# A change to a kernel

A Trainium2 kernel in raw Bass. Each change is traced through the code before it is run; then its result is given, and at the end why.

## The inputs

From the reference program:

~~~python
D_MODEL = 1024
BATCH = 1
SEQ = 2048
DEPTH = 1
DEC_BATCH = 8
DEC_SEQ = 8
PAST_LEN = 2048
PAGE_SIZE = 128
HEAD_DIM = 64
MIX_WIDTH = D_MODEL
A_WIDTH = 3 * MIX_WIDTH // 8
A_HEADS = A_WIDTH // HEAD_DIM
B_WIDTH = 3 * MIX_WIDTH // 8
B_HEADS = B_WIDTH // HEAD_DIM
B_KV_HEADS = B_HEADS // 3
B_KV_WIDTH = B_KV_HEADS * HEAD_DIM
C_WIDTH = MIX_WIDTH - A_WIDTH - B_WIDTH
A_PATTERNS = ((128, 1), (512, 4), (2048, 16))
A_MAX_WINDOW = 2048
B_WINDOW = 128
CONV_WIDTH = 3
FF_DIM = 4 * D_MODEL
NUM_BUCKETS = 32
MAX_DISTANCE = 2048
BLOCK = 128
EPS = 1e-6
SCALE = 1.0 / math.sqrt(HEAD_DIM)
_IN_SIZES = (A_WIDTH, A_WIDTH, A_WIDTH, B_WIDTH, B_KV_WIDTH, B_KV_WIDTH, C_WIDTH, C_WIDTH, C_WIDTH)
IN_WIDTH = sum(_IN_SIZES)
IN_SPLITS = tuple(int(s) for s in np.cumsum(_IN_SIZES)[:-1])
kernel_name = 'hybrid_dilated_swa_conv_decoder_step'
_drawn_inputs = setup_inputs
def setup_inputs(seed: int = 0) -> dict:
    key = jax.random.key(seed)
    ks = jax.random.split(key, 20)
    f32 = jnp.float32
    buf_a = min(A_MAX_WINDOW, PAST_LEN)
    buf_b = min(B_WINDOW, PAST_LEN)
    def nrm(k, shape, s=1.0):
        return s * jax.random.normal(k, shape, f32)
    return {
        'x_prompt': nrm(ks[0], (BATCH, SEQ, D_MODEL)),
        'x_sample': nrm(ks[1], (DEC_BATCH, DEC_SEQ, D_MODEL)),
        'cache_a_k': nrm(ks[2], (DEPTH, DEC_BATCH, buf_a, A_HEADS, HEAD_DIM)),
        'cache_a_v': nrm(ks[3], (DEPTH, DEC_BATCH, buf_a, A_HEADS, HEAD_DIM)),
        'cache_b_k': nrm(ks[4], (DEPTH, DEC_BATCH, buf_b, B_KV_HEADS, HEAD_DIM)),
        'cache_b_v': nrm(ks[5], (DEPTH, DEC_BATCH, buf_b, B_KV_HEADS, HEAD_DIM)),
        'state_conv': nrm(ks[6], (DEPTH, DEC_BATCH, CONV_WIDTH - 1, C_WIDTH)),
        'w_in': nrm(ks[7], (DEPTH, D_MODEL, IN_WIDTH), D_MODEL ** -0.5),
        'w_out': nrm(ks[8], (DEPTH, MIX_WIDTH, D_MODEL), MIX_WIDTH ** -0.5),
        'conv_w': nrm(ks[9], (DEPTH, CONV_WIDTH, C_WIDTH), 0.5),
        'b_sinks': nrm(ks[10], (DEPTH, B_HEADS)),
        'rel_bias': nrm(ks[11], (NUM_BUCKETS, A_HEADS + B_HEADS), 0.5),
        'g_mix_pre': 1.0 + nrm(ks[12], (DEPTH, D_MODEL), 0.1),
        'g_mix_post': 1.0 + nrm(ks[13], (DEPTH, D_MODEL), 0.1),
        'w_up': nrm(ks[14], (DEPTH, D_MODEL, FF_DIM), D_MODEL ** -0.5),
        'w_down': nrm(ks[15], (DEPTH, FF_DIM, D_MODEL), FF_DIM ** -0.5),
        'g_mlp_pre': 1.0 + nrm(ks[16], (DEPTH, D_MODEL), 0.1),
        'g_mlp_post': 1.0 + nrm(ks[17], (DEPTH, D_MODEL), 0.1),
    }
def setup_inputs(seed=0):
    import zlib
    import numpy as np
    out = dict(_drawn_inputs(seed))
    spreads = {}
    factors = {}
    for name, (base, spread) in spreads.items():
        noise = np.random.default_rng([zlib.crc32(name.encode()), seed]).standard_normal(out[name].shape)
        drawn = base * np.exp(spread * noise) if base else spread * noise
        out[name] = __import__('jax').numpy.asarray(drawn.astype(out[name].dtype))
    for name, factor in factors.items():
        out[name] = (out[name] * factor).astype(out[name].dtype)
    return out
~~~

## The kernel

This version passes the check below. Parts that the changes do not touch are left out, as marked.

~~~python
from contextlib import ExitStack
import math
import numpy as np
import concourse.bass as bass
from concourse import mybir
F32 = mybir.dt.float32
F32R = mybir.dt.float32r
ALU = mybir.AluOpType
ACT = mybir.ActivationFunctionType
AX = mybir.AxisListType.X
P = 128
D = 1024
SEQ = 2048
DEC_B, DEC_T = 8, 8
DEC = DEC_B * DEC_T
TOK = SEQ + DEC
TILES = SEQ // P
HD = 64
AH, BH, KVH = 6, 6, 2
AW = AH * HD
BW = BH * HD
KVW = KVH * HD
CW = D - AW - BW
PAST = 2048
BWIN = 128
IN_W = 3 * AW + BW + 2 * KVW + 3 * CW
FBLK = IN_W // P
DBLK = D // P
# ... lines 29 to 32 left out
BUCKETS = 32
# ... lines 34 to 38 left out
    engine.nop(nofuse=True)
def f32(ap):
    return ap.bitcast(F32)
class Phase:
# ... lines 43 to 50 left out
    def sb(self, name, shape, dt=F32):
        return self.ctx.enter_context(self.nc.sbuf_tensor(f"{self.name}_{name}", shape, dt))
    def banks(self, name, n):
        return [self.ctx.enter_context(self.nc.psum_tensor(f"{self.name}_{name}{i}", [P, 512], F32)) for i in range(n)]
    def sem(self, name):
        self.semaphores.append(self.nc.alloc_semaphore(f"{self.name}_{name}"))
        return self.semaphores[-1]
    def sems(self, name, n):
        return [self.sem(f"{name}{i}") for i in range(n)]
    def block(self):
        return self.ctx.enter_context(self.nc.Block())
def copy_cache(engine, cache, out, b, pieces, done):
    rows, width = cache.shape[2], cache.shape[3] * cache.shape[4]
    cache, out = (a.rearrange("l b t h e -> (l b) (t h e)") for a in (cache, out))
    frm = cache[:, DEC_T * width:].rearrange("b (x n) -> b x n", x=pieces)
    to = out[:, 0:(rows - DEC_T) * width].rearrange("b (x n) -> b x n", x=pieces)
    engine.dma_start(to[b], frm[b]).then_inc(done, 16)
REACH = PAST + 2 * DEC_T
# ... lines 69 to 72 left out
PART_W = HD + 2
def project(nc, d):
    ORDER = (CC0, CX0, CB0, CC0 + 1, CX0 + 1, CB0 + 1, BK0, BV0, AK0, AK0 + 1, AK0 + 2, AV0, AV0 + 1, AV0 + 2,
             BQ0, BQ0 + 1, BQ0 + 2, AQ0, AQ0 + 1, AQ0 + 2)
# ... lines 77 to 84 stand in the diff
    NCHUNK = len(SOURCES)
# ... lines 86 to 91 stand in the diff
        return ORDER[i] in (AQ0, AQ0 + 1, AQ0 + 2, BQ0, BQ0 + 1, BQ0 + 2)
    def is_key(i):
        return ORDER[i] in (AK0, AK0 + 1, AK0 + 2, BK0)
    def kept(i):
        return is_query(i) or is_key(i)
    def stores_before(i):
        return sum(kept(x) for x in range(i % 2, i, 2))
    def row_chunks(v):
        return ((15, 1), (16, 1)) if v == 0 else ((0, 4), (4, 4), (8, 4), (12, 4), (16, 1))
    def rows_before(v):
        return sum(len(row_chunks(x)) for x in range(v))
    NROWS = rows_before(KV_BLOCKS)
    def kv_col(v):
        return (2 * AW, 2 * AW + KVW, 0, P, 2 * P, AW, AW + P, AW + 2 * P)[v]
    def row_dmas(x):
        v = max(y for y in range(KV_BLOCKS) if rows_before(y) <= x)
        t0, n = row_chunks(v)[x - rows_before(v)]
        return 2 if v == 1 and t0 == 12 else 1
    def rows_out_before(x):
        return 16 * sum(row_dmas(y) for y in range(x % ROWS, x, ROWS))
    with Phase(nc, "pj") as ph:
# ... lines 113 to 121 stand in the diff
        w_hi = ph.sb("w_hi", [P, 2, DBLK, P], F32R)
        w_lo = ph.sb("w_lo", [P, 2, DBLK, P], F32R)
        proj = ph.sb("proj", [P, 2, TOK])
# ... lines 125 to 139 stand in the diff
        ends_rows = rows[0:2 + 2 * DEC_B, 0, 0:CW]
        const_in = ph.sem("const_in")
        gain_in = ph.sem("gain_in")
        table_in = ph.sem("table_in")
        state_in = ph.sem("state_in")
        hot_in = ph.sems("hot_in", 2)
        table_ones = ph.sem("table_ones")
        source_mm = ph.sem("source_mm")
        source_sb = ph.sem("source_sb")
        source_out = ph.sems("source_out", 2)
# ... lines 150 to 162 stand in the diff
        w_in = ph.sems("w_in", 2)
# ... lines 164 to 171 stand in the diff
        rows_out = ph.sems("rows_out", ROWS)
        u_ready = ph.sem("u_ready")
        conv_step = ph.sem("conv_step")
# ... lines 175 to 179 left out
        new_out = ph.sem("new_out")
        xp = d["x_prompt"].rearrange("b (n p) c -> (b n) p c", p=P)
        xs = d["x_sample"].rearrange("b t c -> (b t) c")
        wv = d["w_in"].rearrange("l (k p) (f m) -> (l f) p k m", p=P, m=P)
        hot = {"far_exact": d["c_bucket_a"], "near": d["c_bucket_near"], "far": d["c_bucket_far"]}
        source = {"far_exact": d["source"], "near": d["source_near"], "far": d["source_far"]}
# ... lines 186 to 194 stand in the diff
                engine.wait_ge(u_ready, 1 + (ORDER[b] - CC0))
            elif ORDER[b] in (CX0, CX0 + 1):
                engine.wait_ge(u_ready, 1 + (ORDER[b] - CX0))
            elif ORDER[b] in (CB0, CB0 + 1):
                engine.wait_ge(conv_done, 1 + (ORDER[b] - CB0))
            if KV_FIRST <= b < KV_FIRST + KV_BLOCKS:
# ... lines 201 to 222 stand in the diff
                    s, col = y % ROWS, kv_col(v)
                    sp.wait_ge(rows_ready, y + 1)
                    at = rows[:, s, 0:n * P].rearrange("p (n c) -> p n c", c=P)
                    if t0 == TILES:
                        sp.dma_start(d["kv"][SEQ:, col:col + P], rows[0:DEC, s, 0:P]).then_inc(rows_out[s], 16)
                        continue
                    if v == 0:
                        sp.dma_start(d["o_b_k_p"].rearrange("l b t h e -> (l b t) (h e)"), rows[:, s, 0:P]).then_inc(rows_out[s], 16)
                        continue
                    to = (d["kv"] if v == 1 else (d["o_a_k_p"] if v < 5 else d["o_a_v_p"]).rearrange(
                        "l b t h e -> (l b t) (h e)"))
                    c0 = col if v == 1 else col % AW
# ... lines 235 to 249 stand in the diff
                if 1 <= i <= FBLK and kept(i - 1):
# ... lines 251 to 296 stand in the diff
                    pe.wait_ge(w_lo_ready, i + 1)
# ... lines 298 to 307 stand in the diff
                    pe.matmul(acc[g][:, 0:n], w_hi[:, i % 2, k, :], h_hi[:, k, cols], start=(k == 0), stop=False)
                    pe.matmul(acc[g][:, 0:n], w_hi[:, i % 2, k, :], h_lo[:, k, cols], start=False, stop=False)
                    last = pe.matmul(acc[g][:, 0:n], w_lo[:, i % 2, k, :], h_hi[:, k, cols], start=False, stop=(k == DBLK - 1))
                last.then_inc(acc_ready, 1)
            def turn_rows(v, c):
                y = rows_before(v) + c
# ... lines 314 to 321 stand in the diff
                    pe.wait_ge(ends_copied, 1)
                for j in range(n):
                    t = t0 + j
# ... lines 325 to 334 stand in the diff
            last.then_inc(state_turned, 1)
            def source_chunk(q):
                what, _, n = SOURCES[q]
                m = source_heads(what)
                pe.wait_ge(hot_in[q % 2], 16 * (q // 2 + 1))
# ... lines 340 to 350 stand in the diff
                    if last_tile(g) == t - 1 and g < NG - 1:
# ... lines 352 to 358 stand in the diff
                    product(i, g)
                    v = i - 1 - KV_FIRST
                    if 0 <= v < KV_BLOCKS and g < len(row_chunks(v)):
# ... lines 362 to 367 stand in the diff
        @block.scalar
        def _(act):
            act.dma_start(table[0:BUCKETS, :], d["rel_bias"]).then_inc(table_in, 16)
            act.dma_start(state[0:2 * DEC_B, :], d["state_conv"].rearrange("l b j c -> (l b j) c")).then_inc(state_in, 16)
            act.dma_start(state[2 * DEC_B:, :], d["conv_w"].rearrange("l j c -> (l j) c")).then_inc(state_in, 16)
            def load_hot(q):
                what, c0, n = SOURCES[q]
                if q >= 2:
                    act.wait_ge(source_mm, q - 1)
                act.dma_start(rows[0:BUCKETS + 1, q % 2, 0:n], hot[what][:, c0:c0 + n]).then_inc(hot_in[q % 2], 16)
            def store_source(q):
                what, c0, n = SOURCES[q]
                m = source_heads(what)
# ... lines 381 to 394 stand in the diff
                    z = 2 * t + half
                    act.wait_ge(turned_ready, z + 1)
# ... lines 397 to 413 stand in the diff
                act.wait_ge(rows_turned, y + 1)
                if y < ROWS:
                    act.wait_ge(conv_out, 64)
                else:
                    act.wait_ge(rows_out[y % ROWS], rows_out_before(y))
                m = rows_of(t0)
                nc.scalar.copy(rows[0:m, y % ROWS, 0:n * P], turned[y % 3][0:m, 0:n * P]).then_inc(rows_ready, 1)
# ... lines 421 to 441 stand in the diff
                if ORDER[i - 1] in (CB0, CB0 + 1):
                    c = ORDER[i - 1] - CB0
                    act.wait_ge(conv_done, c + 1)
                    act.dma_start(d["oct"][c], conv).then_inc(conv_out, 16)
                if i == KV_FIRST:
                    act.wait_ge(ends_turned, 1)
                    for s in range(2):
                        act.wait_ge(source_out[s], 16 * (NCHUNK // 2))
                    nc.scalar.copy(ends_rows, turned[0][0:2 + 2 * DEC_B, 0:CW]).then_inc(ends_copied, 1)
                    act.wait_ge(ends_copied, 1)
# ... lines 452 to 459 stand in the diff
            act.wait_ge(conv_out, 64)
# ... lines 461 to 480 stand in the diff
                    z = 2 * t + half
                    dve.wait_ge(hi_ready, z + 1)
                    src = turned[z % 3][:, :].rearrange("p (k m) -> p k m", m=P)
                    at = (slice(None), slice(4 * half, 4 * half + 4), slice(t * P, t * P + n))
                    nc.vector.tensor_tensor(h_lo[at], src[:, :, 0:n], f32(h_hi[at]), ALU.subtract).then_inc(lo_ready, 1)
            def copy_source(q):
# ... lines 487 to 491 left out
                nc.vector.tensor_copy(rows[0:m, 2 + q % 2, 0:n], acc[4 - q % 2][0:m, 0:n]).then_inc(source_sb, 1)
            def split_lo(i):
                dve.wait_ge(w_hi_ready, i + 1)
                nc.vector.tensor_tensor(w_lo[:, i % 2, :, :], w[:, i % 2, :, :], f32(w_hi[:, i % 2, :, :]),
# ... lines 496 to 513 stand in the diff
                c = ORDER[i] - CX0
                cc, cx = proj[:, (i - 1) % 2, :], proj[:, i % 2, :]
                whole(i)
                if c == 0:
                    dve.wait_ge(turned_ready, 2 * XT)
# ... lines 519 to 524 left out
                nc.vector.tensor_tensor(u[:, 2:], cc[:, 0:SEQ], cx[:, 0:SEQ], ALU.mult).then_inc(conv_step, 1)
                nc.vector.tensor_tensor(u_dec[:, :, 2:], by_batch(cc[:, SEQ:]), by_batch(cx[:, SEQ:]), ALU.mult).then_inc(u_ready, 1)
                dve.wait_ge(u_ready, c + 1)
                dve.wait_ge(conv_step, steps + 3)
                nc.vector.tensor_copy(ends[:, c, 0:2], u[:, SEQ:]).then_inc(ends_ready, 1)
                nc.vector.tensor_copy(ends[:, c, 2:].rearrange("p (b j) -> p b j", j=2), u_dec[:, :, DEC_T:]).then_inc(ends_ready, 1)
                for j in range(3):
                    if j:
                        dve.wait_ge(conv_step, steps + 3 + 2 * j)
                    for to, frm in ((conv[:, 0:SEQ], u[:, j:j + SEQ]), (by_batch(conv[:, SEQ:]), u_dec[:, :, j:j + DEC_T])):
                        if j == 0:
                            nc.vector.tensor_scalar(to, frm, taps[:, c, j:j + 1], None, ALU.mult).then_inc(conv_step, 1)
                        else:
                            nc.vector.scalar_tensor_tensor(to, frm, taps[:, c, j:j + 1], to, ALU.mult, ALU.add).then_inc(conv_step, 1)
            def gate(i):
                c = ORDER[i] - CB0
# ... lines 541 to 559 stand in the diff
                if ORDER[i] in (CB0, CB0 + 1):
                    gate(i)
def bucket_rows(distance, window_counts):
# ... lines 563 to 566 left out
    rows = np.zeros((BUCKETS + 1, len(distance)), np.float32)
    count = window_counts(distance)
    seen = count > 0
    rows[bucket[seen], np.nonzero(seen)[0]] = 1.0
    rows[BUCKETS] = np.where(seen, np.log(np.maximum(count, 1).astype(np.float32)), np.float32(MASKED))
    return rows
def a_counts(distance):
    return sum(((distance >= 0) & (distance <= w) & (distance % s == 0)).astype(np.int32)
               for w, s in ((128, 1), (512, 4), (2048, 16)))
def far_counts(distance):
    return sum(((distance >= 0) & (distance <= w) & (distance % s == 0)).astype(np.int32) for w, s in ((512, 4), (2048, 16)))
def b_counts(distance):
    return ((distance >= 0) & (distance <= BWIN)).astype(np.int32)
def attend(nc, d, keep, early):
# ... lines 581 to 583 left out
    GROUPS, RES = 4, 4
    VW = HD + 1
# ... lines 586 to 603 left out
        at = r * GROUPS * P
# ... lines 605 to 622 left out
    RAW = 3
# ... lines 624 to 630 left out
    with Phase(nc, "at") as ph:
        ident = keep.ident
# ... lines 633 to 653 left out
        ones_ready = ph.sem("ones_ready")
        raw_in = ph.sems("raw_in", RAW)
        raw_used = ph.sem("raw_used")
        far_ready = ph.sem("far_ready")
        start_in = ph.sems("start_in", len(PIECES))
        hi_ready = ph.sem("hi_ready")
        near_in = ph.sems("near_in", 2)
        far_in = ph.sems("far_in", 2)
        bias_near_in = ph.sems("bias_near_in", 2)
        bias_far_in = ph.sems("bias_far_in", 2)
# ... lines 664 to 666 left out
        turned = ph.sem("turned")
# ... lines 668 to 670 left out
        stored = ph.sems("stored", STAGES)
        cache_out = ph.sem("cache_out")
        pt_rows = d["pt"].rearrange("f p t -> (f p) t")
        PW = 3 * AH * (VW + 1)
        block = ph.block()
        @block.sync
        def _(sp):
            def load_raw(x, piece=0):
# ... lines 679 to 686 left out
                for half in range(2):
                    to = raw[half * HD:(half + 1) * HD, x % RAW, :]
                    if x < 2:
                        c = PIECES[x + 2 * piece][1]
                        sp.dma_start(to[:, c], pt_rows[row:row + HD, c]).then_inc(start_in[x + 2 * piece], 16)
                    else:
                        sp.dma_start(to, pt_rows[row:row + HD, 0:SEQ]).then_inc(raw_in[x % RAW], 16)
# ... lines 694 to 698 left out
                    frm = bass.AP(d["kv"].tensor, 2 * AW + KVW + h * HD, [[D, P], [P * D, TILES], [1, HD]])
# ... lines 700 to 716 left out
            def store(j):
# ... lines 718 to 720 left out
                if what == "near":
                    to = bass.AP(d["part"].tensor, at, [[PW, P], [P * PW, TILES], [1, VW + 1]])
                    sp.dma_start(to, stage[:, j % STAGES, :, :]).then_inc(stored[j % STAGES], 16)
                else:
                    for g in range(GROUPS):
                        to = bass.AP(d["part"].tensor, g * 4 * P * PW + at, [[RES * PW, P], [PW, RES], [1, VW + 1]])
                        sp.dma_start(to, stage[:, j % STAGES, 4 * g:4 * g + 4, :]).then_inc(stored[j % STAGES], 16)
# ... lines 728 to 738 left out
            sp.dma_start(ident[:], d["c_ident"]).then_inc(keep.ident_in, 16)
# ... lines 740 to 767 left out
        def _(pool):
            nc.gpsimd.memset(v_near[:, :, :, HD:VW], 1.0).then_inc(ones_ready, 1)
            nc.gpsimd.memset(v_far[:, :, :, HD:VW], 1.0).then_inc(ones_ready, 1)
# ... lines 771 to 810 left out
        def _(pe):
# ... lines 812 to 836 left out
            def turn(n):
                tiles = UNITS[n][1]
                pe.wait_ge(exped, n + 1)
                if n >= T_BANKS:
                    pe.wait_ge(t_copied, n - T_BANKS + 1)
                for c in range(0, sum(tile["n"] for tile in tiles), P):
                    last = pe.transpose(turn_ps[n % T_BANKS][:, c:c + P], prob[:, n % PROBS, c:c + P], ident[:])
                last.then_inc(turned, 1)
# ... lines 845 to 865 left out
            pe.wait_ge(ones_ready, 2)
# ... lines 867 to 953 left out
PROMPT_TILES = 4
# ... lines 955 to 960 left out
        self.ident = ph.sb("ident", [P, P])
# ... lines 962 to 1007 left out
def load_conv(engine, d, m, g, j, t0, n):
    to = m.mixed(g)[:, j, AW + BW:AW + BW + 2 * n].rearrange("p (c t) -> p c t", c=2)
# ... lines 1010 to 1061 left out
def out_and_mlp(nc, d, early):
    SPANS = ((0, 512), (512, 512), (1024, 512), (1536, 576))
    NG = len(SPANS)
    GT = max(n for _, n in SPANS)
# ... lines 1066 to 1069 left out
    HALF = D // HALVES
# ... lines 1071 to 1073 left out
    RAW, SPLIT, AHEAD = RAW_SLOTS, 3, 2
# ... lines 1075 to 1077 left out
    MIX_BLOCKS = (AW + BW) // P
# ... lines 1079 to 1154 left out
    RES = [(what, g, j) for what, g in (("x", 0), ("x", 1), ("x1", 0), ("x", 2), ("x1", 1), ("x", 3), ("x1", 2), ("x1", 3))
           for j in range(len(tiles(g)))]
    def tile_of(g, j):
        return sum(len(tiles(y)) for y in range(g)) + j
# ... lines 1159 to 1169 left out
    NV = len(NORMS)
    with Phase(nc, "ml") as ph:
        eps = ph.sb("eps", [P, 1])
        gain = ph.sb("gain", [P, D])
# ... lines 1174 to 1177 left out
        ident, hx, y, raw, raw_in = early.ident, early.hx, early.y, early.raw, early.raw_in
# ... lines 1179 to 1186 left out
        square = ph.sb("square", [P, D])
        sumsq = ph.sb("sumsq", [P, NV])
        rms = ph.sb("rms", [P, NV])
        rstd = ph.sb("rstd", [P, NV])
        up_ps = ph.banks("up", UP_BANKS)
        y_ps = ph.banks("y", Y_BANKS)
        const_in = ph.sem("const_in")
        gain_in = ph.sem("gain_in")
# ... lines 1195 to 1210 left out
        squared = ph.sem("squared")
        rms_ready = ph.sem("rms_ready")
# ... lines 1213 to 1225 left out
        xp = d["x_prompt"].rearrange("b t c -> (b t) c")
        xs = d["x_sample"].rearrange("b t c -> (b t) c")
# ... lines 1228 to 1282 left out
        def _(pool):
# ... lines 1284 to 1293 left out
            def split_lo(n):
                pool.wait_ge(w_hi_ready, n + 1)
                nc.gpsimd.tensor_tensor(split_of(w_lo, n), raw_of(n), f32(split_of(w_hi, n)),
                                        ALU.subtract).then_inc(w_lo_ready, 1)
# ... lines 1298 to 1430 left out
        def _(act):
            def split_hi(n):
                act.wait_ge(raw_in[n // 2 % RAW], 16 * (n // 2 // RAW + 1))
                if n >= SPLIT:
                    wait_used(act, n - SPLIT)
                nc.scalar.copy(split_of(w_hi, n), raw_of(n)).then_inc(w_hi_ready, 1)
            def hi_mix(step):
# ... lines 1438 to 1441 left out
                if k == SAMPLES:
                    to = a_hi[:, 0:MIX_BLOCKS, GT - DEC:GT]
# ... lines 1444 to 1446 left out
            def hi_conv(g):
# ... lines 1448 to 1450 left out
                for c in range(2):
                    col = AW + BW + c * P
                    to = halves(g)[0][:, MIX_BLOCKS + c, 0:PROMPT_TILES * P].rearrange("p (j t) -> p j t", t=P)
# ... lines 1454 to 1492 left out
            def rms_of(which, g, j, src):
                v, m = NORMS.index((which, g, j)), tiles(g)[j][1]
                act.wait_ge(squared, v)
                nc.scalar.activation(square[0:m, :], src, ACT.Square, scale=D ** -0.5,
                                     accum_out=sumsq[0:m, v:v + 1]).then_inc(squared, 1)
# ... lines 1498 to 1581 left out
        def _(dve):
# ... lines 1583 to 1626 left out
            def add_y(step):
# ... lines 1628 to 1630 left out
                for j, (t0, m) in enumerate(tiles(g)):
                    q = FIRST_Q[step] + j
                    to = into[0:m, j, half * HALF:(half + 1) * HALF]
# ... lines 1634 to 1657 left out
            def scale(which, g, j, to, frm, by):
# ... lines 1659 to 1727 left out
        self.ident = ph.sb("ident", [P, P])
        self.ident_in = ph.sem("ident_in")
        self.minus_sink = ph.sb("minus_sink", [QH, 1])
        self.bias = ph.sb("bias", [P, A_KEYS + B_KEYS])
# ... lines 1732 to 1740 left out
        self.const_in = ph.sem("const_in")
# ... lines 1742 to 1753 left out
def load_decode_bias(sp, d, keep, bias_rows, q):
    rows = slice(q * AH, (q + 1) * AH)
# ... lines 1756 to 1781 left out
def decode(nc, d, keep, early):
# ... lines 1783 to 1786 left out
    CHUNK_COLS = ((0, 512), (512, 512), (1024, A_KEYS - 1024), (A_KEYS, B_KEYS))
# ... lines 1788 to 1792 left out
    with Phase(nc, "de") as ph:
        ident = keep.ident
# ... lines 1795 to 1806 left out
        rows = ph.sb("rows", [DEC_T, 2, AW + BW])
# ... lines 1808 to 1831 left out
        rows_out = ph.sems("rows_out", 2)
# ... lines 1833 to 2050 left out
            def invert(b):
                s, at = b % 2, NORM * b
                dve.wait_ge(exped, 2 * (b + 1))
                nc.vector.tensor_copy(total[RIGHT, s, :], total[LEFT, s, :]).then_inc(norm_step, 1)
                dve.wait_ge(norm_step, at + 1)
                nc.vector.reciprocal(inverse[BOTH, :], total[BOTH, s, :]).then_inc(norm_step, 1)
                dve.wait_ge(norm_step, at + 2)
                if b:
                    dve.wait_ge(picked, 2 * b)
                for i in range(2):
                    nc.vector.tensor_scalar(picked_by[BOTH, i, :], keep.pick[BOTH, :], inverse[BOTH, i:i + 1], None, ALU.mult).then_inc(norm_step, 1)
# ... lines 2062 to 2092 left out
    scale = np.ones((P, FBLK), np.float32)
# ... lines 2094 to 2140 left out
    for name, shape in _OUTS:
# ... lines 2142 to 2145 left out
~~~

## The check

Each version is built for the chip and then run in the instruction-level simulator with its race detector on. The run must end, and the outputs must be finite and agree with the reference within bounds. A version can fail by a data race, a semaphore race, a deadlock, NaN or inf, wrong values, a read of memory that it has not written, or a refusal by the build. The simulator fills memory that was never written with NaN and refuses most reads of bytes that still belong to an earlier tile.

## Change 1, to the kernel above

~~~diff
--- before.py
+++ after.py
@@ -77,8 +77,10 @@
     KV_FIRST, KV_BLOCKS = 6, 8
     COLS = ((0, 424), (424, 424), (848, 424), (1272, 424), (1696, 416))
     NG = len(COLS)
-    ACT_G, DVE_G = (0, 2, 4), (1, 3)
     XT = TILES + 1
+    X_SLOTS = 8
+    SPREAD = 4
+    NSPREAD = -(-XT // SPREAD)
     ROWS = 4
     SOURCES = ([("far_exact", c, min(512, REACH - c)) for c in range(0, REACH, 512)] + [("near", 0, NEAR_COLS)] +
                [("far", c, FAR_COLS // 2) for c in (0, FAR_COLS // 2)])
@@ -86,6 +88,13 @@
     assert sorted(ORDER) == list(range(FBLK)) and COLS[-1][0] + COLS[-1][1] == TOK
     def rows_of(t):
         return DEC if t == TILES else P
+    def squared_by_act(t):
+        return t % 2 == 0
+    def squares_before(t):
+        return sum(squared_by_act(y) == squared_by_act(t) for y in range(t))
+    ACT_SQUARES = sum(squared_by_act(t) for t in range(XT))
+    def spread_chunk(c):
+        return (c * SPREAD * P, SPREAD * P) if c < NSPREAD - 1 else (SEQ, DEC)
     def last_tile(g):
         return -(-(COLS[g][0] + COLS[g][1]) // P) - 1
     def is_query(i):
@@ -113,9 +122,11 @@
         ident = ph.sb("ident", [P, P])
         scale = ph.sb("scale", [P, FBLK])
         eps = ph.sb("eps", [P, 1])
-        sumsq = ph.sb("sumsq", [P, 2])
-        rms = ph.sb("rms", [P, 2])
-        rstd = ph.sb("rstd", [P, 2])
+        gain = ph.sb("gain", [P, DBLK])
+        mean = ph.sb("mean", [P, XT])
+        rms = ph.sb("rms", [P, XT])
+        rstd = ph.sb("rstd", [P, XT])
+        rstd_of = ph.sb("rstd_of", [P, TOK])
         h_hi = ph.sb("h_hi", [P, DBLK, TOK], F32R)
         h_lo = ph.sb("h_lo", [P, DBLK, TOK], F32R)
         w = ph.sb("w", [P, 2, DBLK, P])
@@ -125,15 +136,15 @@
         work = ph.sb("work", [P, 4352])
         rows = ph.sb("rows", [P, ROWS, 512])
         table = ph.sb("table", [BUCKETS + 1, AH + BH])
-        state = ph.sb("state", [2 * DEC_B + 3, CW])
         taps = ph.sb("taps", [P, 2, 3])
         past = ph.sb("past", [P, 2, DEC_B, 2])
         ends = ph.sb("ends", [P, 2, 2 + 2 * DEC_B])
         acc = ph.banks("acc", NG)
         turned = ph.banks("turned", 3)
-        gain = proj[:, 1, 0:D]
-        x = work[:, 0:2 * D].rearrange("p (s c) -> p s c", s=2)
-        xn = work[:, 2 * D:4 * D].rearrange("p (s c) -> p s c", s=2)
+        diag = work[:, 0:SPREAD * P * NSPREAD]
+        ones = work[:, 4 * D:4 * D + P]
+        state = rows[0:2 * DEC_B + 3, 2, 0:CW]
+        gain_rows = rows[0:DBLK, 3, 0:P]
         u = work[:, 0:SEQ + 2]
         conv = work[:, SEQ + 2:SEQ + 2 + TOK]
         u_dec = work[:, SEQ + 2 + TOK:SEQ + 2 + TOK + DEC_B * (DEC_T + 2)].rearrange("p (b t) -> p b t", b=DEC_B)
@@ -150,13 +161,20 @@
         spread_out = ph.sem("spread_out")
         state_turned = ph.sem("state_turned")
         state_ready = ph.sem("state_ready")
-        x_in = ph.sems("x_in", 2)
-        squared = ph.sem("squared")
+        x_in = ph.sems("x_in", XT)
+        mean_filled = ph.sem("mean_filled")
+        act_squared = ph.sem("act_squared")
+        dve_squared = ph.sem("dve_squared")
         eps_ready = ph.sem("eps_ready")
+        ones_ready = ph.sem("ones_ready")
         rms_ready = ph.sem("rms_ready")
-        xg_ready = ph.sem("xg_ready")
         rstd_ready = ph.sem("rstd_ready")
-        xn_ready = ph.sem("xn_ready")
+        diag_ready = ph.sem("diag_ready")
+        spread_ready = ph.sem("spread_ready")
+        rstd_spread = ph.sem("rstd_spread")
+        gain_ready = ph.sem("gain_ready")
+        scale_in = ph.sem("scale_in")
+        w_scaled = ph.sem("w_scaled")
         turned_ready = ph.sem("turned_ready")
         hi_ready = ph.sem("hi_ready")
         lo_ready = ph.sem("lo_ready")
@@ -164,8 +182,7 @@
         w_hi_ready = ph.sem("w_hi_ready")
         w_lo_ready = ph.sem("w_lo_ready")
         acc_ready = ph.sem("acc_ready")
-        even_out = ph.sem("even_out")
-        odd_out = ph.sem("odd_out")
+        acc_out = ph.sem("acc_out")
         stored = ph.sems("stored", 2)
         rows_turned = ph.sem("rows_turned")
         rows_ready = ph.sem("rows_ready")
@@ -186,9 +203,14 @@
         def source_heads(what):
             return AH + BH if what == "near" else AH
         block = ph.block()
+        def x_of(t):
+            y = t % X_SLOTS
+            at = work[:, y * D:(y + 1) * D] if y < 4 else proj[:, (y - 4) // 2, (y - 4) % 2 * D:((y - 4) % 2 + 1) * D]
+            return at[0:rows_of(t), :]
+        def wait_squared(engine, t):
+            engine.wait_ge(act_squared if squared_by_act(t) else dve_squared, squares_before(t) + 1)
         def wait_slot_free(engine, i):
             if i < 2:
-                engine.wait_ge(xg_ready, XT)
                 return
             b = i - 2
             if ORDER[b] in (CC0, CC0 + 1):
@@ -201,22 +223,27 @@
                 engine.wait_ge(rows_turned, rows_before(b - KV_FIRST + 1))
             if kept(b):
                 engine.wait_ge(stored[i % 2], 16 * stores_before(i))
+        def load_x(engine, t):
+            if t >= X_SLOTS:
+                engine.wait_ge(turned_ready, 2 * (t - X_SLOTS + 1))
+                wait_squared(engine, t - X_SLOTS)
+            engine.dma_start(x_of(t), xs if t == TILES else xp[t]).then_inc(x_in[t], 16)
         @block.sync
         def _(sp):
-            def load_x(t):
-                if t >= 2:
-                    sp.wait_ge(squared, t - 1)
-                    sp.wait_ge(xg_ready, t - 1)
-                n = rows_of(t)
-                sp.dma_start(x[0:n, t % 2, :], xs if t == TILES else xp[t]).then_inc(x_in[t % 2], 16)
             def load_w(i):
                 if i >= 2:
                     sp.wait_ge(w_lo_ready, i - 1)
                 sp.dma_start(w[:, i % 2, :, :], wv[ORDER[i]]).then_inc(w_in[i % 2], 16)
             def store(i):
-                sp.wait_ge(even_out, (i + 1) * len(ACT_G))
-                sp.wait_ge(odd_out, (i + 1) * len(DVE_G))
+                sp.wait_ge(acc_out, (i + 1) * NG)
                 sp.dma_start(d["pt"][ORDER[i]], proj[:, i % 2, :]).then_inc(stored[i % 2], 16)
+            def store_new():
+                for s in range(ROWS):
+                    sp.wait_ge(rows_out[s], rows_out_before(NROWS + (s - NROWS) % ROWS))
+                for out, c0, wd, n in ((d["o_a_k_s"], 0, AW, PAST), (d["o_a_v_s"], AW, AW, PAST),
+                                       (d["o_b_k_s"], 2 * AW, KVW, BWIN), (d["o_b_v_s"], 2 * AW + KVW, KVW, BWIN)):
+                    dst = out[0].rearrange("b t h e -> b t (h e)")[:, n - DEC_T:n, :]
+                    sp.dma_start(dst, d["kv"][SEQ:, c0:c0 + wd].rearrange("(b t) c -> b t c", t=DEC_T)).then_inc(new_out, 16)
             def store_rows(v):
                 for c, (t0, n) in enumerate(row_chunks(v)):
                     y = rows_before(v) + c
@@ -235,15 +262,16 @@
                     sp.dma_start(to[t0 * P:(t0 + n) * P, c0:c0 + P].rearrange("(n p) c -> p n c", p=P), at).then_inc(rows_out[s], 16)
                     if v == 1 and t0 == 12:
                         sp.dma_start(d["o_b_v_p"].rearrange("l b t h e -> (l b t) (h e)"), rows[:, s, 3 * P:4 * P]).then_inc(rows_out[s], 16)
-            load_x(0)
-            sp.dma_start(gain, d["g_mix_pre"].partition_broadcast(P)).then_inc(gain_in, 16)
-            load_x(1)
             sp.dma_start(ident[:], d["c_ident"]).then_inc(const_in, 16)
-            sp.dma_start(scale[:], d["c_scale"]).then_inc(const_in, 16)
+            load_x(sp, 0)
+            load_x(sp, 1)
             load_w(0)
-            load_w(1)
+            sp.dma_start(gain_rows, d["g_mix_pre"].rearrange("l (k p) -> (l k) p", p=P)).then_inc(gain_in, 16)
             for t in range(2, XT):
-                load_x(t)
+                load_x(sp, t)
+                if t == X_SLOTS - 1:
+                    load_w(1)
+                    sp.dma_start(scale[:], d["c_scale"]).then_inc(scale_in, 16)
             for i in range(FBLK + 2):
                 if i + 2 < FBLK:
                     load_w(i + 2)
@@ -251,46 +279,45 @@
                     store(i - 1)
                 if KV_FIRST <= i - 2 < KV_FIRST + KV_BLOCKS:
                     store_rows(i - 2 - KV_FIRST)
+                if i == KV_FIRST + KV_BLOCKS + 2:
+                    store_new()
             for s in range(2):
                 sp.wait_ge(stored[s], 16 * stores_before(FBLK + s))
-            for s in range(ROWS):
-                sp.wait_ge(rows_out[s], rows_out_before(NROWS + (s - NROWS) % ROWS))
-            for out, c0, wd, n in ((d["o_a_k_s"], 0, AW, PAST), (d["o_a_v_s"], AW, AW, PAST),
-                                   (d["o_b_k_s"], 2 * AW, KVW, BWIN), (d["o_b_v_s"], 2 * AW + KVW, KVW, BWIN)):
-                dst = out[0].rearrange("b t h e -> b t (h e)")[:, n - DEC_T:n, :]
-                sp.dma_start(dst, d["kv"][SEQ:, c0:c0 + wd].rearrange("(b t) c -> b t c", t=DEC_T)).then_inc(new_out, 16)
             sp.wait_ge(new_out, 64)
         @block.gpsimd
         def _(pool):
-            def scale_gain(t):
-                n = rows_of(t)
-                if t == 0:
-                    pool.wait_ge(gain_in, 16)
-                pool.wait_ge(x_in[t % 2], 16 * (t // 2 + 1))
-                if t >= 2:
-                    pool.wait_ge(turned_ready, 2 * (t - 1))
-                nc.gpsimd.tensor_tensor(xn[0:n, t % 2, :], x[0:n, t % 2, :], gain[0:n, :], ALU.mult).then_inc(xg_ready, 1)
-            for t in range(XT):
-                scale_gain(t)
+            nc.gpsimd.memset(ones[:], 1.0).then_inc(ones_ready, 1)
+            def scale_weights(i):
+                pool.wait_ge(w_in[i % 2], 16 * (i // 2 + 1))
+                if i == 0:
+                    pool.wait_ge(gain_ready, 1)
+                nc.gpsimd.tensor_tensor(w[:, i % 2, :, :], w[:, i % 2, :, :], gain[:].unsqueeze(2).to_broadcast([P, DBLK, P]),
+                                        ALU.mult).then_inc(w_scaled, 1)
+            for i in range(4):
+                scale_weights(i)
             for s in range(2):
                 pool.wait_ge(source_out[s], 16 * (NCHUNK // 2))
             for what, cols in (("near", NEAR_COLS), ("far", FAR_COLS)):
                 for h in range(source_heads(what)):
                     frm = bass.AP(source[what].tensor, h * cols, [[0, P], [1, cols]])
                     pool.dma_start(d[f"spread_{what}"][h], frm).then_inc(spread_out, 16)
+            for i in range(4, FBLK):
+                scale_weights(i)
             pool.wait_ge(spread_out, 16 * (2 * AH + BH))
         @block.tensor
         def _(pe):
             def turn(t):
                 n = rows_of(t)
-                pe.wait_ge(xn_ready, t + 1)
+                pe.wait_ge(x_in[t], 16)
+                if t == 0:
+                    pe.wait_ge(const_in, 16)
                 for half in range(2):
                     z = 2 * t + half
                     if z >= 3:
                         pe.wait_ge(lo_ready, z - 2)
                     for j in range(4):
                         k = 4 * half + j
-                        last = pe.transpose(turned[z % 3][:, j * P:j * P + n], xn[0:n, t % 2, k * P:(k + 1) * P], ident[0:n, 0:n])
+                        last = pe.transpose(turned[z % 3][:, j * P:j * P + n], x_of(t)[:, k * P:(k + 1) * P], ident[0:n, 0:n])
                     last.then_inc(turned_ready, 1)
             def product(i, g):
                 if g == 0:
@@ -298,10 +325,7 @@
                 if i == 0:
                     pe.wait_ge(lo_ready, 2 * (last_tile(g) + 1))
                 else:
-                    if g % 2:
-                        pe.wait_ge(odd_out, (i - 1) * len(DVE_G) + g // 2 + 1)
-                    else:
-                        pe.wait_ge(even_out, (i - 1) * len(ACT_G) + g // 2 + 1)
+                    pe.wait_ge(acc_out, (i - 1) * NG + g + 1)
                 c0, n = COLS[g]
                 cols = slice(c0, c0 + n)
                 for k in range(DBLK):
@@ -314,8 +338,7 @@
                 t0, n = row_chunks(v)[c]
                 i = KV_FIRST + v
                 if c == 0:
-                    pe.wait_ge(even_out, (i + 1) * len(ACT_G))
-                    pe.wait_ge(odd_out, (i + 1) * len(DVE_G))
+                    pe.wait_ge(acc_out, (i + 1) * NG)
                 if y >= 3:
                     pe.wait_ge(rows_ready, y - 2)
                 else:
@@ -325,10 +348,24 @@
                     m = rows_of(t)
                     last = pe.transpose(turned[y % 3][0:m, j * P:(j + 1) * P], proj[:, i % 2, t * P:t * P + m], ident[:, :])
                 last.then_inc(rows_turned, 1)
-            pe.wait_ge(const_in, 32)
+            def spread(c):
+                z = 2 * XT + c
+                if c < 3:
+                    pe.wait_ge(lo_ready, z - 2)
+                else:
+                    pe.wait_ge(rstd_spread, c - 2)
+                pe.wait_ge(diag_ready, c + 1)
+                pe.wait_ge(ones_ready, 1)
+                n = spread_chunk(c)[1]
+                m = min(n, P)
+                pe.matmul(turned[z % 3][:, 0:n], ones[0:m, :], diag[0:m, c * SPREAD * P:c * SPREAD * P + n],
+                          start=True, stop=True).then_inc(spread_ready, 1)
+            turn(0)
             pe.wait_ge(table_in, 16)
             pe.wait_ge(table_ones, 1)
             pe.wait_ge(state_in, 32)
+            pe.wait_ge(gain_in, 16)
+            pe.transpose(acc[3][:, 64:64 + DBLK], gain_rows, ident[0:DBLK, 0:DBLK])
             for c in range(2):
                 last = pe.transpose(acc[3][:, c * 32:c * 32 + 2 * DEC_B + 3], state[:, c * P:(c + 1) * P],
                                     ident[0:2 * DEC_B + 3, 0:2 * DEC_B + 3])
@@ -340,11 +377,13 @@
                 if q >= 2:
                     pe.wait_ge(source_sb, q - 1)
                 if q == 1:
+                    pe.wait_ge(gain_ready, 1)
                     pe.wait_ge(state_ready, 2)
                 pe.matmul(acc[4 - q % 2][0:m, 0:n], table[:, 0:m],
                           rows[0:BUCKETS + 1, q % 2, 0:n], start=True, stop=True).then_inc(source_mm, 1)
             for t in range(XT):
-                turn(t)
+                if t:
+                    turn(t)
                 if t < NCHUNK:
                     source_chunk(t)
                 for g in range(NG):
@@ -352,7 +391,8 @@
                         if g == 3:
                             pe.wait_ge(source_sb, NCHUNK)
                         product(0, g)
-            pe.wait_ge(source_sb, NCHUNK)
+            for c in range(NSPREAD):
+                spread(c)
             product(0, NG - 1)
             for i in range(1, FBLK):
                 for g in range(NG):
@@ -362,6 +402,7 @@
                         turn_rows(v, g)
                 if i == KV_FIRST - 1:
                     pe.wait_ge(ends_ready, 4)
+                    pe.wait_ge(rstd_spread, NSPREAD)
                     for c in range(2):
                         last = pe.transpose(turned[0][0:2 + 2 * DEC_B, c * P:(c + 1) * P], ends[:, c, :], ident[:, :])
                     last.then_inc(ends_turned, 1)
@@ -381,14 +422,12 @@
                 act.wait_ge(source_sb, q + 1)
                 act.dma_start(source[what][:, c0:c0 + n], rows[0:m, 2 + q % 2, 0:n]).then_inc(source_out[q % 2], 16)
             def square(t):
-                n, s = rows_of(t), t % 2
-                act.wait_ge(x_in[s], 16 * (t // 2 + 1))
-                act.wait_ge(squared, t)
-                if t >= 2:
-                    act.wait_ge(rstd_ready, t - 1)
-                nc.scalar.activation(proj[0:n, 0, 0:D], x[0:n, s, :], ACT.Square, scale=D ** -0.5, accum_out=sumsq[0:n, s:s + 1]).then_inc(squared, 1)
-                act.wait_ge(squared, t + 1)
-                nc.scalar.activation(rms[0:n, s:s + 1], sumsq[0:n, s:s + 1], ACT.Sqrt, bias=eps[0:n, :]).then_inc(rms_ready, 1)
+                n = rows_of(t)
+                act.wait_ge(x_in[t], 16)
+                act.wait_ge(act_squared, squares_before(t))
+                act.wait_ge(mean_filled, 1)
+                nc.scalar.activation(rstd_of[0:n, 0:D], x_of(t), ACT.Square, scale=D ** -0.5,
+                                     accum_out=mean[0:n, t:t + 1]).then_inc(act_squared, 1)
             def hi_tile(t):
                 n = rows_of(t)
                 for half in range(2):
@@ -397,17 +436,14 @@
                     src = turned[z % 3][:, :].rearrange("p (k m) -> p k m", m=P)
                     nc.scalar.copy(h_hi[:, 4 * half:4 * half + 4, t * P:t * P + n], src[:, :, 0:n]).then_inc(hi_ready, 1)
             def split_hi(i):
-                act.wait_ge(w_in[i % 2], 16 * (i // 2 + 1))
+                act.wait_ge(w_scaled, i + 1)
                 if i >= 2:
                     act.wait_ge(acc_ready, (i - 1) * NG)
                 nc.scalar.copy(w_hi[:, i % 2, :, :], w[:, i % 2, :, :]).then_inc(w_hi_ready, 1)
-            def evict(i, g):
-                act.wait_ge(acc_ready, i * NG + g + 1)
-                if g == 0:
-                    wait_slot_free(act, i)
-                c0, n = COLS[g]
-                f = ORDER[i]
-                nc.scalar.activation(proj[:, i % 2, c0:c0 + n], acc[g][:, 0:n], ACT.Copy, scale=scale[:, f:f + 1]).then_inc(even_out, 1)
+            def copy_spread(c):
+                c0, n = spread_chunk(c)
+                act.wait_ge(spread_ready, c + 1)
+                nc.scalar.copy(rstd_of[:, c0:c0 + n], turned[(2 * XT + c) % 3][:, 0:n]).then_inc(rstd_spread, 1)
             def copy_rows(v, c):
                 y = rows_before(v) + c
                 t0, n = row_chunks(v)[c]
@@ -421,21 +457,21 @@
             load_hot(0)
             load_hot(1)
             act.wait_ge(eps_ready, 1)
-            square(0)
             for t in range(XT):
-                if t + 1 < XT:
-                    square(t + 1)
+                if squared_by_act(t):
+                    square(t)
                 hi_tile(t)
                 if 2 <= t + 2 < NCHUNK:
                     load_hot(t + 2)
                 if t < NCHUNK:
                     store_source(t)
-                if t == 1:
-                    act.wait_ge(const_in, 32)
-                    split_hi(0)
-                if t == 2:
-                    split_hi(1)
-            act.wait_ge(squared, XT)
+                if t == 2 or t == 10:
+                    split_hi(t // 10)
+            act.wait_ge(act_squared, ACT_SQUARES)
+            act.wait_ge(dve_squared, XT - ACT_SQUARES)
+            nc.scalar.activation(rms[:], mean[:], ACT.Sqrt, bias=eps[:]).then_inc(rms_ready, 1)
+            for c in range(NSPREAD):
+                copy_spread(c)
             for i in range(FBLK):
                 if i >= 1 and i + 1 < FBLK:
                     split_hi(i + 1)
@@ -452,8 +488,6 @@
                     act.dma_start(d["o_conv_p"].rearrange("l b j c -> (l b j) c"), ends_rows[0:2, :]).then_inc(conv_out, 16)
                     act.dma_start(d["o_conv_s"].rearrange("l b j c -> (l b j) c"), ends_rows[2:, :]).then_inc(conv_out, 16)
                 for g in range(NG):
-                    if g in ACT_G:
-                        evict(i, g)
                     v = i - 1 - KV_FIRST
                     if 0 <= v < KV_BLOCKS and g < len(row_chunks(v)):
                         copy_rows(v, g)
@@ -461,20 +495,32 @@
         @block.vector
         def _(dve):
             nc.vector.memset(eps[:], EPS).then_inc(eps_ready, 1)
+            nc.vector.memset(mean[:], 1.0).then_inc(mean_filled, 1)
             nc.vector.memset(table[BUCKETS:BUCKETS + 1, :], 1.0).then_inc(table_ones, 1)
             dve.wait_ge(state_turned, 1)
             turned_state = acc[3][:, 0:64].rearrange("p (c x) -> p c x", c=2)
+            nc.vector.tensor_copy(gain[:], acc[3][:, 64:64 + DBLK]).then_inc(gain_ready, 1)
             nc.vector.tensor_copy(taps[:], turned_state[:, :, 2 * DEC_B:2 * DEC_B + 3]).then_inc(state_ready, 1)
             nc.vector.tensor_copy(past[:].rearrange("p c b j -> p c (b j)"), turned_state[:, :, 0:2 * DEC_B]).then_inc(state_ready, 1)
-            def normalise(t):
-                n, s = rows_of(t), t % 2
-                dve.wait_ge(rms_ready, t + 1)
-                if t >= 2:
-                    dve.wait_ge(xn_ready, t - 1)
-                nc.vector.reciprocal(rstd[0:n, s:s + 1], rms[0:n, s:s + 1]).then_inc(rstd_ready, 1)
-                dve.wait_ge(rstd_ready, t + 1)
-                dve.wait_ge(xg_ready, t + 1)
-                nc.vector.tensor_scalar(xn[0:n, s, :], xn[0:n, s, :], rstd[0:n, s:s + 1], None, ALU.mult).then_inc(xn_ready, 1)
+            def square(t):
+                n = rows_of(t)
+                dve.wait_ge(x_in[t], 16)
+                dve.wait_ge(mean_filled, 1)
+                dve.wait_ge(dve_squared, squares_before(t))
+                nc.vector.tensor_tensor_reduce(rstd_of[0:n, D:2 * D], x_of(t), x_of(t), 1.0 / D, 0.0,
+                                               ALU.mult, ALU.add, mean[0:n, t:t + 1]).then_inc(dve_squared, 1)
+            def invert():
+                dve.wait_ge(rms_ready, 1)
+                nc.vector.reciprocal(rstd[:], rms[:]).then_inc(rstd_ready, 1)
+                dve.wait_ge(rstd_ready, 1)
+                dve.wait_ge(turned_ready, 2 * XT)
+                for c in range(NSPREAD):
+                    n = spread_chunk(c)[1]
+                    m = min(n, P)
+                    to = diag[0:m, c * SPREAD * P:c * SPREAD * P + n].rearrange("p (t m) -> p t m", m=m)
+                    shape = [m, n // m, m]
+                    by = rstd[0:m, c * SPREAD:c * SPREAD + n // m].unsqueeze(2).to_broadcast(shape)
+                    nc.vector.tensor_tensor(to, ident[0:m, 0:m].unsqueeze(1).to_broadcast(shape), by, ALU.mult).then_inc(diag_ready, 1)
             def lo_tile(t):
                 n = rows_of(t)
                 for half in range(2):
@@ -496,18 +542,19 @@
                                         ALU.subtract).then_inc(w_lo_ready, 1)
             def evict(i, g):
                 dve.wait_ge(acc_ready, i * NG + g + 1)
-                if g == DVE_G[0]:
+                if g == 0:
                     wait_slot_free(dve, i)
-                    if i == 0:
-                        dve.wait_ge(squared, XT)
-                    if i == 1:
-                        dve.wait_ge(xg_ready, XT)
                 c0, n = COLS[g]
                 f = ORDER[i]
-                nc.vector.tensor_scalar(proj[:, i % 2, c0:c0 + n], acc[g][:, 0:n], scale[:, f:f + 1], None, ALU.mult).then_inc(odd_out, 1)
+                if i == 0:
+                    dve.wait_ge(rstd_spread, NSPREAD if g == NG - 1 else -(-(c0 + n) // (SPREAD * P)))
+                    dve.wait_ge(scale_in, 16)
+                if i == 0 and g == 0:
+                    dve.wait_ge(const_in, 16)
+                nc.vector.scalar_tensor_tensor(proj[:, i % 2, c0:c0 + n], acc[g][:, 0:n], scale[:, f:f + 1], rstd_of[:, c0:c0 + n],
+                                               ALU.mult, ALU.mult).then_inc(acc_out, 1)
             def whole(i):
-                dve.wait_ge(even_out, (i + 1) * len(ACT_G))
-                dve.wait_ge(odd_out, (i + 1) * len(DVE_G))
+                dve.wait_ge(acc_out, (i + 1) * NG)
             def by_batch(ap):
                 return ap.rearrange("p (b t) -> p b t", b=DEC_B)
             def convolve(i):
@@ -541,19 +588,19 @@
                 whole(i)
                 dve.wait_ge(conv_step, 9 * (c + 1))
                 nc.vector.tensor_tensor(conv, conv, proj[:, i % 2, :], ALU.mult).then_inc(conv_done, 1)
-            normalise(0)
             for t in range(XT):
-                if t + 1 < XT:
-                    normalise(t + 1)
+                if not squared_by_act(t):
+                    square(t)
                 lo_tile(t)
                 if t < NCHUNK:
                     copy_source(t)
-                if t == 1 or t == 2:
-                    split_lo(t - 1)
+                if t == 2 or t == 10:
+                    split_lo(t // 10)
+            invert()
             for i in range(FBLK):
                 if i >= 1 and i + 1 < FBLK:
                     split_lo(i + 1)
-                for g in DVE_G:
+                for g in range(NG):
                     evict(i, g)
                 if ORDER[i] in (CX0, CX0 + 1):
                     convolve(i)
~~~

### Trace

1. Hunks in order.
- Constants: the ACT/DVE bank split goes. `X_SLOTS = 8`, `SPREAD = 4` and NSPREAD = ceil(17/4) = 5 arrive, with helpers for which engine squares which tile.
- SBUF: `sumsq` goes. `gain`, `mean`, `rms`, `rstd` and `rstd_of` [P,2112] arrive. `state` and `gain_rows` move into `rows` slots 2 and 3; `diag` and `ones` alias `work`.
- Semaphores: `x_in` per tile, `acc_out` replacing even/odd, and several others.
- `x_of`, `wait_squared`, `wait_slot_free`, `load_x`: eight x slots, four in `work` and four in `proj`.
- SP: new load order; `store_new` moves to i = 16.
- Pool: `ones` memset, `scale_weights` in place on `w`.
- PE: transposes raw x, transposes gain into `acc[3]`, and runs `spread` into `turned`.
- ACT: squares of even tiles, one Sqrt, `copy_spread`; no evictions.
- DVE: squares of odd tiles, `invert`, and every eviction through `scalar_tensor_tensor`.

2. Space, since `rstd_of` adds 8448 B. All allocations of the phase are printed. Bytes per partition: h_hi and h_lo 135168; w, w_hi and w_lo 24576; proj 16896; work 17408; rows 8192; rstd_of 8448; ident 512; scale 80; table 48, taps 24, past 128, ends 144; gain 32, eps 4, three [P,17] tensors 204. The sum is 211864. The Trainium skill's SBUF page gives about 208 KiB usable, which is 212992. The margin is about 1,000 B, and rounding the small tensors to 32 B takes about 170 of it. It fits narrowly; the builder's exact reserve remains a small risk.

3. Do x slots get overwritten too early? Tile 8 reuses slot 0. `load_x` waits `turned_ready` 2*(8-8+1) = 2 and the square of tile 0 (`act_squared` 1). Tile 15 reuses slot 7: `turned_ready` 16, `dve_squared` 4. Tile 16 reuses slot 0 again: `turned_ready` 18, and tile 8 is ACT's fifth square, so `act_squared` 5. PE and the squaring engine are the only readers, so both are covered. Each tile has its own `x_in`, so no count mixes two DMAs.

4. Do `diag` (`work` 0:2560) and evictions into `proj` hit live x? `invert` waits `rms_ready`, which ACT raises after `act_squared` 9 and `dve_squared` 8, and then `turned_ready` 34. All readers have finished. DVE evicts only after `invert`. `ones` sits at 4096:4224, outside the x slots, and `spread` waits `ones_ready`. `convolve` later writes over `diag` and `ones`, after evict(0,4), which waits `rstd_spread` 5, hence after all five matmuls. Closed.

5. Statistics. `mean` is filled with 1.0, so partitions 64-127 of column 16 are defined; both squarers wait `mean_filled`. ACT sums (x·D^-0.5)², and DVE passes scale 1/D, start 0.0, mult, add, into separate columns. Scratch is `rstd_of` 0:1024 for ACT and 1024:2048 for DVE; each engine waits its earlier square. `copy_spread` writes `rstd_of` only after ACT has waited for all squares. `invert` reads `ident` without a direct `const_in` wait, but PE waited `const_in` 16 before turn(0) and DVE waits PE's `turned_ready`. Closed.

6. The spread. z = 34..38 gives banks 1, 2, 0, 1, 2. c = 0 waits `lo_ready` 32, meaning z = 31, the last user of bank 1, has been read; `lo_tile` itself waits `hi_ready`, so ACT's read is done too. c = 3 waits `rstd_spread` 1, the copy out of bank 1. Chunk 4 is (2048, 64): m = 64, n//m = 1, reading rstd[0:64, 16:17]. Ones-transposed times a diagonal gives rstd[m] in column m on all partitions, one nonzero term each. The `ends` transposes into `turned[0]` wait `rstd_spread` 5.

7. Eviction. evict(0,g) needs chunks up to c0+n: 424, 848, 1272, 1696 give 1, 2, 3, 4, and the last bank 5. The inputs are one PSUM tensor, one SBUF tensor and an SBUF pointer scalar; the Trainium skill's PSUM page permits at most one PSUM tensor input, which holds. PE's reuse of bank g waits `(i - 1) * NG + g + 1` on `acc_out`, matching DVE's order 0..4. For i ≥ 1 the wait on `rstd_spread` 5 has already passed on DVE.

8. Gain. `gain_rows` [8,128] transposes to [128,8] in `acc[3]` columns 64:72, beside the state at 0:19 and 32:51. One `state_turned` increment follows all three; the TensorE page says matmuls complete in program order. Does anything reuse bank 3 before DVE reads it? source_chunk(1) waits `gain_ready` 1 and `state_ready` 2. `copy_source` writes `rows` slots 2 and 3 only after DVE's `state_turned` wait; `load_hot` uses slots 0 and 1. Gain value [p,k] is g[k·128+p], matching `(k p)` in `wv`.

9. Weights. `split_hi(i)` waits `w_scaled` i+1; `split_lo` waits `w_hi_ready`; `load_w(i)` waits `w_lo_ready` i-1. The chain SP, Pool, ACT, DVE, SP orders the in-place multiply on both slots. gain·w, raw x and a per-token rstd at eviction equal the former normalised product.

10. Deadlock early? `gain_ready` needs turn(0), `table_in`, `state_in` and `gain_in`. turn(0) needs only x0 and ident, having z = 0, 1; all those DMAs are issued without a wait on DVE. ACT's split_hi(0) at t = 2 needs Pool's first scaling, which needs w0 and gain only. Block 1 is loaded at SP's t = 7 without a wait and split at t = 10. Pool's scale 2 and 3 need splits 0 and 1, then `source_out`; ACT issues the source stores at t < 8, independent of Pool. Scale 4 needs split_lo(2), inside the loop at i = 1, and does not depend on the spread DMAs finishing.

11. The removed `pe.wait_ge(source_sb, NCHUNK)` before product(0,4): NCHUNK = 5+1+2 = 8, and `acc[4]` held source chunks. product(0,3) runs at t = 14 (last_tile(3) = 13) and PE waited 8 there. Covered.

12. Late loop. For v ≥ 1 chunk 4 needs chunk 0 of the same v stored, since ROWS = 4. SP reaches that at i = v+8 after load_w(v+10), needing split_lo(v+8), and possibly store(v+7), needing evict(v+7,4). PE's product(v+7,4) precedes turn_rows(v,4) and depends through turn_rows(v,3) only on the copy of chunk 0. No cycle. DVE's rows wait for block i-2 is met by PE during i-1. `store_new` at i = 16 follows the last `store_rows` (i = 15), and waits on all `rows_out` before reading `d["kv"]`.

13. Weighing. No race, cycle or unwritten read was found. The riskiest new access is `diag` over x slots in `work`, closed by `dve.wait_ge(turned_ready, 2 * XT)` together with `rms_ready`. The remaining doubts are the roughly 1 KiB SBUF margin and the build's acceptance of `tensor_tensor_reduce`. The forecast is a pass.

Verdict before the run: it passes the check (chance of passing: 81 in 100).

### Result

The version passed the check. It also gave the right result on a Trainium2 chip.

## Why change 1 passed

A near version deadlocked:

~~~text
DeadlockException: Deadlock detected!
simulate(): machine quiescent with 17 timeline(s) still parked — deadlock:
  Core 0: ACT waits for PL, PL waits for DVE, DVE waits for ACT.
  Core 0: ACT is stuck at I-3269 (TensorCopy, kernel.py:444): pj_w_scaled (Sem143) is 0 and must be >= 1. PL I-239 (TensorTensor, kernel.py:296) would add 1, but comes 7 instructions after I-230, where PL is stuck; 19 more instructions would add to it.
  Core 0: PL is stuck at I-230 (DMACopy, kernel.py:230): pj_dve_squared (Sem133) is 1 and must be >= 2. DVE I-24797 (ISA, k
~~~

From that version to this one:

~~~diff
--- before.py
+++ after.py
@@ -265,12 +265,12 @@
             sp.dma_start(ident[:], d["c_ident"]).then_inc(const_in, 16)
             load_x(sp, 0)
-            load_x(sp, 2)
+            load_x(sp, 1)
             load_w(0)
             sp.dma_start(gain_rows, d["g_mix_pre"].rearrange("l (k p) -> (l k) p", p=P)).then_inc(gain_in, 16)
-            for t in range(4, XT, 2):
+            for t in range(2, XT):
                 load_x(sp, t)
-                if t == 10:
+                if t == X_SLOTS - 1:
                     load_w(1)
-            sp.dma_start(scale[:], d["c_scale"]).then_inc(scale_in, 16)
+                    sp.dma_start(scale[:], d["c_scale"]).then_inc(scale_in, 16)
             for i in range(FBLK + 2):
                 if i + 2 < FBLK:
@@ -288,6 +288,4 @@
         def _(pool):
             nc.gpsimd.memset(ones[:], 1.0).then_inc(ones_ready, 1)
-            for t in range(1, XT, 2):
-                load_x(pool, t)
             def scale_weights(i):
                 pool.wait_ge(w_in[i % 2], 16 * (i // 2 + 1))
~~~

The place most likely to break is the start-up ring between the loads of `x` and the first weight block. ACT and DVE stop at t = 2 for block 0: `split_hi` waits `act.wait_ge(w_scaled, i + 1)`, and `split_lo` waits `w_hi_ready`. From t = 8 on, `load_x` waits for squares made by those same engines.

The near version ran `for t in range(1, XT, 2): load_x(pool, t)` before any `scale_weights`. Its message shows Pool stuck at DMACopy I-230 with `pj_dve_squared` at 1, needing 2. That is tile 11, which waits for the square of tile 3. DVE was held at t = 2 (likely in `split_lo(0)`, since the message is cut there). ACT was stuck with `pj_w_scaled` at 0, and Pool's scaling I-239 came after I-230.

This version keeps loads of `x` off Pool, so `scale_weights(0)` needs only `w_in` and `gain_ready`. SP issues `load_w(0)` before any waiting load, and `if t == X_SLOTS - 1:` puts `load_w(1)` at t = 7, ahead of the first load that waits, t = 8. The split at t = 10 can therefore be met. The rule is in-order issue on each engine, from the code, with the message confirming the ring.

The trace in hindsight. Step 10 decided it: the first scaling "needs w0 and gain only", and block 1 is loaded "at SP's t = 7 without a wait".

One clause of step 10 is false: "ACT issues the source stores at t < 8, independent of Pool". Stores 0 to 2 precede `split_hi(0)`, but stores 3 to 7 follow it in ACT's order and need `w_scaled` 1. Pool supplies that before its `source_out` wait, so no ring forms.

Step 2's sum recounts to 211864 B. The result settles both doubts of step 13: the SBUF margin and `tensor_tensor_reduce` were accepted.

To carry over. When loads that wait on slot reuse are given to an engine that also produces something, check whether the engines freeing those slots first wait for that product, and that it comes before the first waiting load in that engine's order.
